# A change to a kernel

A Trainium2 kernel in raw Bass for eight cores. Each change is traced through the code before it is run; then its result is given, and at the end why.

## The inputs

From the reference program:

~~~python
D_MODEL = 1024
BATCH = 8
SEQ = 2048
DEPTH = 1
DEC_BATCH = 128
DEC_SEQ = 1
PAST_LEN = 16384
D_MIX = 2 * D_MODEL
SSD_WIDTH = (3 * D_MIX) // 4
SSD_HEAD_DIM = 64
SSD_HEADS = SSD_WIDTH // SSD_HEAD_DIM
SSD_GROUPS = 4
SSD_HEADS_PER_GROUP = SSD_HEADS // SSD_GROUPS
SSD_STATE = 64
SSD_CONV_W = 4
SSD_CHUNK = 128
CONV_DIM = SSD_WIDTH + 2 * SSD_GROUPS * SSD_STATE
POOL_WIDTH = D_MIX - SSD_WIDTH
POOL_WINDOWS = (2, 4, 8, 16)
POOL_GROUPS = len(POOL_WINDOWS)
POOL_GROUP_DIM = POOL_WIDTH // POOL_GROUPS
POOL_MAX = max(POOL_WINDOWS)
D_FF = 128 * ((8 * D_MODEL // 3 + 127) // 128)
FFN_CONV_W = 3
IN_COLS = SSD_WIDTH + CONV_DIM + SSD_HEADS + POOL_WIDTH
EPS = 1e-6
def setup_inputs(seed: int = 0) -> dict:
    key = jax.random.key(seed)
    ks = jax.random.split(key, 24)
    f32 = jnp.float32
    L = DEPTH
    def nrm(k, shape, scale):
        return jax.random.normal(k, shape, f32) * scale
    dt0 = jnp.exp(jax.random.uniform(ks[10], (L, SSD_HEADS), f32, math.log(1e-3), math.log(1e-1)))
    return {
        "x_prompt": nrm(ks[0], (BATCH, SEQ, D_MODEL), 1.0),
        "x_sample": nrm(ks[1], (DEC_BATCH, DEC_SEQ, D_MODEL), 1.0),
        "state_ssm": nrm(ks[2], (L, DEC_BATCH, SSD_HEADS, SSD_HEAD_DIM, SSD_STATE), 0.1),
        "state_conv": nrm(ks[3], (L, DEC_BATCH, SSD_CONV_W - 1, CONV_DIM), 1.0),
        "state_pool": nrm(ks[4], (L, DEC_BATCH, POOL_MAX - 1, POOL_WIDTH), 1.0),
        "state_ffn_conv": nrm(ks[5], (L, DEC_BATCH, FFN_CONV_W - 1, 2 * D_FF), 1.0),
        "norm1_w": 1.0 + nrm(ks[6], (L, D_MODEL), 0.02),
        "w_in": nrm(ks[7], (L, D_MODEL, IN_COLS), D_MODEL ** -0.5),
        "conv_w": nrm(ks[8], (L, SSD_CONV_W, CONV_DIM), SSD_CONV_W ** -0.5),
        "conv_b": nrm(ks[9], (L, CONV_DIM), 0.02),
        "dt_bias": dt0 + jnp.log(-jnp.expm1(-dt0)),
        "a_log": jnp.log(jax.random.uniform(ks[11], (L, SSD_HEADS), f32, 1.0, 16.0)),
        "d_skip": 1.0 + nrm(ks[12], (L, SSD_HEADS), 0.1),
        "ssd_norm_w": 1.0 + nrm(ks[13], (L, SSD_WIDTH), 0.02),
        "pool_w": nrm(ks[14], (L, POOL_GROUPS, POOL_GROUP_DIM, POOL_GROUP_DIM), POOL_GROUP_DIM ** -0.5),
        "pool_scale": 1.0 + nrm(ks[15], (L, POOL_WIDTH), 0.1),
        "w_out": nrm(ks[16], (L, D_MIX, D_MODEL), D_MIX ** -0.5),
        "norm2_w": 1.0 + nrm(ks[17], (L, D_MODEL), 0.02),
        "w_up": nrm(ks[18], (L, D_MODEL, 2 * D_FF), D_MODEL ** -0.5),
        "ffn_conv_w": nrm(ks[19], (L, FFN_CONV_W, 2 * D_FF), FFN_CONV_W ** -0.5),
        "ffn_conv_b": nrm(ks[20], (L, 2 * D_FF), 0.02),
        "w_down": nrm(ks[21], (L, D_FF, D_MODEL), D_FF ** -0.5),
        "final_norm_w": 1.0 + nrm(ks[22], (D_MODEL,), 0.02),
    }
~~~

## The kernel

This version passes the check below. Parts that the changes do not touch are left out, as marked.

~~~python
import contextlib
import numpy as np
import concourse.bass as bass
import concourse.mybir as mybir
from concourse.bass_utils import run_bass_kernel_spmd
F32 = mybir.dt.float32
BF16 = mybir.dt.bfloat16
AF = mybir.ActivationFunctionType
ALU = mybir.AluOpType
AX = mybir.AxisListType
NCORES = 8
D = 1024
SEQ = 2048
NS = 16
# ... lines 15 to 21 left out
DFF = 2816
# ... lines 23 to 25 left out
T2 = 512
NT1 = SEQ // T1
NT2 = SEQ // T2
NEGBIG = -30000.0
class Signal:
# ... lines 31 to 35 left out
    def did(self, *event):
        self.count += self.step
        self.table[event] = self.count
        return self.sem, self.step
    def after(self, *event):
        return self.sem, self.table.get(event, 1)
    def total(self):
        return self.sem, max(self.table.values(), default=1)
def bc(ap, shape):
    return ap.to_broadcast(list(shape))
def build_pass(table):
# ... lines 47 to 49 left out
    EI, EO = "ExternalInput", "ExternalOutput"
# ... lines 51 to 55 left out
    st_ffn = dram("st_ffn", [NS, 2, 2 * DFF], EI)
# ... lines 57 to 73 left out
    y_p = dram("y_p", [SEQ, D], EO)
    y_s = dram("y_s", [NS, D], EO)
# ... lines 76 to 81 left out
    ffn_p = dram("ffn_p", [2, 2 * DFF], EO)
    ffn_s = dram("ffn_s", [NS, 2, 2 * DFF], EO)
    x2s = dram("x2s", [SEQ + NS, D], "Internal")
# ... lines 85 to 89 left out
    st = contextlib.ExitStack()
    def signal(name, step=1):
        return Signal(nc, st, name, table, step)
    def sb(stack, name, shape, dt=F32):
        return stack.enter_context(nc.sbuf_tensor(name, list(shape), dt))
    ps = st.enter_context(nc.psum_tensor("ps", [128, 8, 512], F32))
    ident = sb(st, "ident", [128, 128])
    identb = sb(st, "identb", [128, 128], BF16)
    tri = sb(st, "tri", [128, 128])
    ones = sb(st, "ones", [128, 128])
    negtri = sb(st, "negtri", [128, 128], BF16)
    tri16 = sb(st, "tri16", [128, 128], BF16)
    vecA = sb(st, "vecA", [128, 112])
    vecB = sb(st, "vecB", [128, 176])
    a_bc = sb(st, "a_bc", [128, H])
    dtb_bc = sb(st, "dtb_bc", [128, H])
# ... lines 106 to 112 stand in the diff
    ssdw = vecA[:, 96:108]
    pscale = vecA[:, 108:112]
    def cw(k, c):
        return vecA[:, 16 + k * 16 + c:17 + k * 16 + c]
    def cb(c):
        return vecA[:, 80 + c:81 + c]
    def fw(k, c):
        return vecB[:, k * 44 + c:k * 44 + c + 1]
    def fb(c):
        return vecB[:, 132 + c:133 + c]
# ... lines 123 to 172 left out
    init_pool = signal("init_pool")
    init_dve = signal("init_dve")
    xin_ld = [signal(f"xin_ld{j}", 16) for j in range(2)]
    xres_ld = [signal(f"xres_ld{j}", 16) for j in range(2)]
    x2_st = [signal(f"x2_st{j}", 16) for j in range(2)]
    chan_bt = signal("chan_bt")
    win_edge = signal("win_edge")
# ... lines 180 to 187 stand in the diff
    f_hn_dve = signal("f_hn_dve")
    up_mm = signal("up_mm")
    up_act = signal("up_act")
    up_dve = signal("up_dve")
    up_pool = signal("up_pool")
    dn_mm = signal("dn_mm")
    dn_act = signal("dn_act")
    dn_dve = signal("dn_dve")
    stf_ld = signal("stf_ld", 16)
    stf_tr = signal("stf_tr")
    stf_dve = signal("stf_dve")
    smp_up_mm = signal("smp_up_mm")
    smp_up_act = signal("smp_up_act")
    smp_up_dve = signal("smp_up_dve")
    row_tr = signal("row_tr")
    row_act = signal("row_act")
    row_st = signal("row_st", 16)
# ... lines 205 to 207 left out
    tail_st = signal("tail_st", 16)
    ws = st.enter_context(contextlib.ExitStack())
    WA = sb(ws, "WA", [128, 8 * INC + 16 * D], BF16)
    w_in_sb = WA[:, 0:8 * INC].rearrange("p (k c) -> p k c", k=8)
    w_out_sb = WA[:, 8 * INC:8 * INC + 16 * D].rearrange("p (k c) -> p k c", k=16)
    pw16 = sb(ws, "pw16", [128, 4, 128], BF16)
    junk = sb(ws, "junk", [128, D], BF16)
# ... lines 215 to 220 stand in the diff
    zs = sb(sst, "zs", [NS, SSDW])
    Rs = sb(sst, "Rs", [128, 16, NS])
    stc_tok = sb(sst, "stc_tok", [48, CONVD])
    stcT = sb(sst, "stcT", [128, 16, NS, 3])
    accs = sb(sst, "accs", [128, 16, NS])
    tmps = sb(sst, "tmps", [128, 16, NS])
    xa_s = sb(sst, "xa_s", [128, 16, NS])
    xbc_tok = sb(sst, "xbc_tok", [NS, CONVD])
    raw_tok = sb(sst, "raw_tok", [NS, CONVD])
    vTs = sb(sst, "vTs", [128, 4, NS])
    v_tok = sb(sst, "v_tok", [NS, POOLW])
    stp_tok = [sb(sst, f"stp_tok{i}", [120, POOLW]) for i in range(2)]
# ... lines 233 to 258 left out
    with nc.Block() as block:
        @block.sync
        def _(e):
            for i, (dst, pieces) in enumerate(vec_pieces):
                if i:
                    e.wait_ge(*vec_tr.after(i - 1))
                r0 = 0
                for src, n in pieces:
                    e.dma_start(out=stage_v[r0:r0 + n, :], in_=src).then_inc(*vec_in[i].did(r0))
# ... lines 268 to 270 left out
            e.dma_start(out=D_bc[:], in_=d_skip.partition_broadcast(128)).then_inc(*bc_in.did("D"))
            e.dma_start(out=fnw_bc[:], in_=final_norm_w.partition_broadcast(128)).then_inc(*bc_in.did("fnw"))
# ... lines 273 to 275 left out
            e.dma_start(out=conv_s[:, 2, :], in_=raw_tok[:]).then_inc(*smp_out.did("conv"))
# ... lines 277 to 290 left out
            e.wait_ge(*spread_st.total())
# ... lines 292 to 310 left out
            e.dma_start(out=x2s[SEQ:SEQ + NS, :], in_=xs_in[:]).then_inc(*smp_out.did("x2"))
            e.wait_ge(*smp_out.total())
            for i in range(3):
                e.wait_ge(*hb_st[i].total())
        @block.gpsimd
        def _(e):
            e.memset(ident[:], 1.0).then_inc(*const_made.did("ident1"))
            e.wait_ge(*const_made.after("ident1"))
            e.affine_select(ident[:], ident[:], [[-1, 128]], ALU.is_equal, 0.0,
                            base=0, channel_multiplier=1).then_inc(*const_made.did("ident"))
# ... lines 321 to 354 left out
        def _(e):
            def rstd(col, n, rows, ev):
# ... lines 357 to 389 left out
            for g in range(4):
                e.wait_ge(*smp_pe.after("pool", g))
                e.activation(ycatTs[:, 12 + g, :], ps[:, 7, 64 + g * NS:64 + (g + 1) * NS], AF.Copy,
                             scale=pscale[:, g:g + 1]).then_inc(*smp_act.did("pool", g))
# ... lines 394 to 401 left out
            for g in range(4):
                if g:
                    e.wait_ge(*smp_act.after("ysq", g - 1))
                e.activation(junk[0:NS, 0:384], y_tok[:, g * 384:(g + 1) * 384], AF.Square,
                             accum_out=ssq4[0:NS, g:g + 1]).then_inc(*smp_act.did("ysq", g))
# ... lines 407 to 409 left out
            for g in range(4):
                e.activation(y_tok[:, g * 384:(g + 1) * 384], y_tok[:, g * 384:(g + 1) * 384], AF.Copy,
                             scale=ssq4[0:NS, g:g + 1]).then_inc(*smp_act.did("yn", g))
# ... lines 413 to 441 left out
            e.tensor_tensor(accs[:], Rs[:], bcw(3), ALU.mult).then_inc(*smp_dve.did("acc", 3))
# ... lines 443 to 447 left out
                e.tensor_tensor(tmps[:], stcT[:, :, :, k], bcw(k), ALU.mult).then_inc(*smp_dve.did("tap", k))
# ... lines 449 to 472 left out
            e.tensor_tensor(Tb[:, 0, :], B_r[:], C_r[:], ALU.mult).then_inc(*smp_dve.did("bc"))
# ... lines 474 to 626 left out
    CBANK = (3, 4, 7)
    SUMS = []
# ... lines 629 to 644 left out
    with nc.Block() as block:
# ... lines 646 to 985 left out
        def _(e):
# ... lines 987 to 993 left out
            for ti in range(NT1):
# ... lines 995 to 1000 left out
                for c in range(16):
                    R = Rst[c % 2]
# ... lines 1003 to 1005 left out
                    e.tensor_copy(R[:, 0:3], halo[:, c, :]).then_inc(*conv_pool.did(ti, c, "load"))
                    e.wait_ge(*conv_act.after(ti, c, "raw"))
                    e.wait_ge(*conv_pool.after(ti, c, "load"))
                    e.tensor_copy(halo[:, c, :], R[:, T1:T1 + 3]).then_inc(*conv_pool.did(ti, c, "save"))
# ... lines 1010 to 1027 left out
        def _(e):
            norm_tile(e, 0)
            for ti in range(NT1):
                for j in range(2):
# ... lines 1032 to 1034 left out
                    e.activation(dt_tok[:, j, :], dt_tok[:, j, :], AF.Ln, bias=1.0,
                                 scale=1.0).then_inc(*dt_act.did(ti, j, "dt"))
# ... lines 1037 to 1046 left out
                for c in range(16):
                    R = Rst[c % 2]
                    accp = ps[:, CBANK[c % 3], 0:T1]
# ... lines 1050 to 1060 left out
                for g in range(4):
                    e.wait_ge(*pool_mm.after(ti, g | 1))
                    e.activation(ycatT[:, 12 + g, :], ps[:, 5 + g // 2, (g % 2) * T1:(g % 2 + 1) * T1], AF.Copy,
                                 scale=pscale[:, g:g + 1]).then_inc(*win_act.did(ti, g))
# ... lines 1065 to 1075 left out
            for q in range(6):
                e.wait_ge(*tail_pe.after("state", q))
                e.activation(ybuf[:, q * 128:(q + 1) * 128], ps[:, q % 2, 0:128], AF.Copy).then_inc(*tail_act.did("state", q))
        @block.vector
        def _(e):
            for h in range(H):
                e.tensor_scalar(Dmat[:, h, :], ident[:], D_bc[:, h:h + 1], None, ALU.mult).then_inc(*init_dve.did(h))
            hn_evict(e, 0, (0, 1))
            for ti in range(NT1):
                for j in range(2):
                    e.wait_ge(*proj_mm.after(ti, "dt", 1))
                    e.tensor_tensor(dt_tok[:, j, :], ps[:, 2, j * 128:j * 128 + H], dtb_bc[:],
                                    ALU.add).then_inc(*dt_dve.did(ti, j))
                for c in range(16):
                    R = Rst[c % 2]
                    accp = ps[:, CBANK[c % 3], 0:T1]
                    e.wait_ge(*conv_act.after(ti, c, "tap"))
                    e.wait_ge(*conv_pool.after(ti, c, "load"))
                    for k in range(3):
                        if k:
                            e.wait_ge(*conv_dve.after(ti, c, k - 1))
                        e.scalar_tensor_tensor(accp, R[:, k:k + T1], cw(k, c), accp,
                                               ALU.mult, ALU.add).then_inc(*conv_dve.did(ti, c, k))
                    if c >= 2:
                        chan_evict(e, ti, c - 2)
                for g in range(4):
                    e.wait_ge(*win_pool.after(ti, "sum", LASTSUM[g]))
# ... lines 1103 to 1106 left out
                    if ti == 0:
# ... lines 1108 to 1111 left out
                        e.tensor_tensor(junkB[:, 0:n], WIN[g][:, 15:15 + n], invc[:, 0:n],
                                        ALU.mult).then_inc(*win_edge.did(g, "mean"))
# ... lines 1114 to 1122 left out
        def _(e):
            hn_transpose(e, 0, (0, 1))
            for ti in range(NT1):
# ... lines 1126 to 1144 left out
                for c in range(16):
                    col = SSDW + c * 128
                    if c >= 3:
                        e.wait_ge(*(chan_act.after(ti, c - 3, "silu")))
# ... lines 1149 to 1164 left out
            for q in range(4):
                if q < 2:
                    e.wait_ge(*ssd_dve.after(NT1 - 1, 1, "state", q))
                else:
                    e.wait_ge(*tail_act.after("conv", q - 2))
                e.wait_ge(*conv_pool.total())
                for i in range(4):
                    t = e.transpose(ps[0:3, 6 + q % 2, i * 128:(i + 1) * 128], halo[:, q * 4 + i, :], ident[:])
                t.then_inc(*tail_pe.did("conv", q))
            e.wait_ge(*tail_act.after("conv", 2))
            for i in range(4):
                t = e.transpose(ps[0:15, 6, i * 128:(i + 1) * 128], V[:, i, T1:T1 + 15], ident[:])
            t.then_inc(*tail_pe.did("pool"))
            for q in range(6):
                e.wait_ge(*(res_dve.after(NT1 - 1, 1, q) if q < 2 else tail_act.after("state", q - 2)))
                e.transpose(ps[:, q % 2, 0:128], H32[:, q * 128:(q + 1) * 128], ident[:]).then_inc(*tail_pe.did("state", q))
    pst.close()
    ws.close()
    fst = contextlib.ExitStack()
    w_up_sb = sb(fst, "w_up_sb", [128, 8, 2 * DFF], BF16)
    w_dn_sb = sb(fst, "w_dn_sb", [128, 22, D], BF16)
# ... lines 1186 to 1348 stand in the diff
            for b, (lo, hi) in enumerate(UPB):
                e.dma_start(out=w_up_sb[:, :, lo * 128:hi * 128],
                            in_=w_up_v[:, :, lo * 128:hi * 128]).then_inc(*w_up_in[b].did())
            for fc in range(22):
                e.dma_start(out=w_dn_sb[:, fc, :], in_=w_down[fc * 128:(fc + 1) * 128, :]).then_inc(*w_dn_in.did(fc))
            e.wait_ge(*halo2_made.after())
            for t in range(NT2):
# ... lines 1356 to 1504 stand in the diff
def build_nc():
    table = {}
    build_pass(table)
    return build_pass(table)
_NC_CACHE = {}
def kernel(x_prompt, x_sample, state_ssm, state_conv, state_pool, state_ffn_conv,
# ... lines 1511 to 1550 left out
    R = res.results
# ... lines 1552 to 1565 left out
~~~

## The check

Each version is built for the chip and then run in the instruction-level simulator with its race detector on. The run must end, and the outputs must be finite and agree with the reference within bounds. A version can fail by a data race, a semaphore race, a deadlock, NaN or inf, wrong values, a read of memory that it has not written, or a refusal by the build. The simulator fills memory that was never written with NaN and refuses most reads of bytes that still belong to an earlier tile.

## Change 1, to the kernel above

~~~diff
--- before.py
+++ after.py
@@ -106,7 +106,6 @@
     D_bc = sb(st, "D_bc", [128, H])
     fnw_bc = sb(st, "fnw_bc", [128, D])
     invc = sb(st, "invc", [128, 16])
-    stage_v = sb(st, "stage_v", [128, 128])
     eps_t = sb(st, "eps_t", [128, 1])
     n1w = vecA[:, 0:8]
     n2w = vecA[:, 8:16]
@@ -180,8 +179,8 @@
     halo2_made = signal("halo2_made")
     w_up_in = [signal(f"w_up_in{i}", 16) for i in range(12)]
     w_dn_in = signal("w_dn_in", 16)
-    xb_ld = [signal(f"xb_ld{j}", 16) for j in range(4)]
-    ag_ld = [signal(f"ag_ld{j}", 16) for j in range(2)]
+    xb_ld = [signal(f"xb_ld{j}", 16) for j in range(2)]
+    xr_ld = [signal(f"xr_ld{j}", 16) for j in range(2)]
     y_st = [signal(f"y_st{j}", 16) for j in range(2)]
     f_norm_act = signal("f_norm_act")
     f_hn_tr = signal("f_hn_tr")
@@ -215,6 +214,7 @@
     ssq = sb(ws, "ssq", [128, 8])
     ssq4 = sb(ws, "ssq4", [128, 4])
     sst = contextlib.ExitStack()
+    stage_v = sb(sst, "stage_v", [128, 128])
     xs_in = sb(sst, "xs_in", [NS, D])
     hnTs = sb(sst, "hnTs", [128, 8, NS], BF16)
     dt_s = sb(sst, "dt_s", [NS, H])
@@ -1186,163 +1186,186 @@
     w_up_v = w_up.rearrange("(k p) c -> p k c", p=128)
     halo2 = sb(fst, "halo2", [128, 44, 2])
     ssq2 = sb(fst, "ssq2", [128, 8])
-    xin2 = [sb(fst, f"xin2_{i}", [128, D]) for i in range(2)]
+    hn2T = sb(fst, "hn2T", [128, 8, T2], BF16)
+    hnS = sb(fst, "hnS", [128, 8, NS], BF16)
+    R = sb(fst, "R", [128, 4, 2 + T2])
+    A = sb(fst, "A", [128, 4, T2])
+    actT = sb(fst, "actT", [128, 22, T2], BF16)
+    actS = sb(fst, "actS", [128, 22, NS], BF16)
+    xb = sb(fst, "xb", [128, 2, D])
+    xr = sb(fst, "xr", [128, 2, D])
+    uraw = sb(fst, "uraw", [128, 44 * NS])
     junk2 = sb(fst, "junk2", [128, D], BF16)
-    hn2T = sb(fst, "hn2T", [128, 8, T2], BF16)
-    RR = sb(fst, "RR", [128, 4, 2 + T2])
-    xb = [xin2[0][:], xin2[1][:], RR[:, 0:2, :].rearrange("p a b -> p (a b)")[:, 0:D],
-          RR[:, 2:4, :].rearrange("p a b -> p (a b)")[:, 0:D]]
-    ag = [sb(fst, f"ag{i}", [128, T2]) for i in range(2)]
-    actT = sb(fst, "actT", [128, 22, T2], BF16)
-    stf_tok = sb(fst, "stf_tok", [32, 4 * 128])
-    stfT = sb(fst, "stfT", [128, 44, NS, 2])
-    uraw = sb(fst, "uraw", [128, 44, NS])
-    rst2 = sb(fst, "rst2", [16, 512])
+    stf_in = xr[:].rearrange("p a b -> p (a b)")[:, 0:11 * 128].rearrange("p (q c) -> p q c", q=11)
+    stfT = xb[:].rearrange("p a b -> p (a b)")[:, 0:44 * NS * 2]
+    stfV = stfT.rearrange("p (c b k) -> p c b k", c=44, b=NS)
+    Aflat = A[:].rearrange("p a b -> p (a b)")
+    SW = 22 * NS
+    accS = [Aflat[:, 0:SW], Aflat[:, SW:2 * SW]]
+    tmpS = Aflat[:, 2 * SW:3 * SW]
+    rows_s = Aflat[:, 3 * SW:3 * SW + 768].rearrange("p (i c) -> p i c", i=6)
+    rows_p = Aflat[:, 3 * SW + 768:3 * SW + 896]
     UPB = []
     for g4 in range(6):
         lo, hi = 4 * g4, min(22, 4 * g4 + 4)
         UPB += [(lo, hi), (22 + lo, 22 + hi)]
     up_block = {cc: b for b, (lo, hi) in enumerate(UPB) for cc in range(lo, hi)}
-    stf_flat = st_ffn.rearrange("b k c -> (b k) c")
-    SMP = NT2
-    def subtiles(t):
-        return [(0, NS)] if t == SMP else [(j, 128) for j in range(4)]
+    LAST = NT2 - 1
+    SJ = 4
+    def norm_blocks(t):
+        return [(j, 128) for j in range(4)] + ([(SJ, NS)] if t == LAST else [])
     def Rt(half, fc):
-        return RR[:, 2 * half + fc % 2, :]
-    def before3(t, fc):
-        return (t, fc - 3) if fc >= 3 else (t - 1, (21, 19, 20)[fc])
-    def half_cols(v, half):
-        return v[:, half * 22:(half + 1) * 22]
+        return R[:, 2 * half + fc % 2, :]
+    def At(half, fc):
+        return A[:, 2 * half + fc % 2, :]
+    def dn_bank(j):
+        return 6 if j % 2 == 0 else 4
+    def c3(v):
+        return v.rearrange("p (c b) -> p c b", c=22)
     with nc.Block() as block:
-        def load_tile(e, t):
-            if t == SMP:
-                for pc in range(11):
-                    if pc:
-                        e.wait_ge(*stf_tr.after(pc - 1))
-                    e.dma_start(out=stf_tok[:], in_=stf_flat[:, pc * 512:(pc + 1) * 512]).then_inc(*stf_ld.did(pc))
-            for j, nr in subtiles(t):
-                if t:
-                    if j < 2:
-                        e.wait_ge(*f_hn_tr.after(t - 1, j, 1))
-                    else:
-                        for fc in (20, 21):
-                            e.wait_ge(*up_dve.after(t - 1, fc, j - 2, 1))
-                            e.wait_ge(*up_pool.after(t - 1, fc, j - 2, "save"))
-                r0 = t * T2 + j * 128
-                e.dma_start(out=xb[j][0:nr, :], in_=x2s[r0:r0 + nr, :]).then_inc(*xb_ld[j].did(t))
-        def store_tile(e, t):
-            for j, nr in subtiles(t):
-                r0 = t * T2 + j * 128
-                for hh in range(2):
-                    if j:
-                        e.wait_ge(*y_st[hh].after(t, j - 1))
-                    elif t < SMP:
-                        e.wait_ge(*up_dve.after(t, 20 + hh, "act"))
-                    else:
-                        e.wait_ge(*(smp_up_dve.after("act") if hh == 0 else y_st[1].after(t - 1, 3)))
-                    e.dma_start(out=ag[hh][0:nr, :], in_=x2s[r0:r0 + nr, hh * 512:(hh + 1) * 512]).then_inc(*ag_ld[hh].did(t, j))
-                for hh in range(2):
-                    e.wait_ge(*dn_dve.after(t, j, hh, "y"))
-                    dst = (y_s if t == SMP else y_p[r0:r0 + nr, :])[:, hh * 512:(hh + 1) * 512]
-                    e.dma_start(out=dst, in_=ag[hh][0:nr, :]).then_inc(*y_st[hh].did(t, j))
-        def norm_rows(e, t):
-            for j, nr in subtiles(t):
-                sq = ssq2[0:nr, j:j + 1]
-                if j:
-                    e.wait_ge(*f_norm_act.after(t, j - 1, "xn"))
-                e.wait_ge(*xb_ld[j].after(t))
-                e.activation(junk2[0:nr, :], xb[j][0:nr, :], AF.Square, accum_out=sq).then_inc(*f_norm_act.did(t, j, "sq"))
-                e.wait_ge(*f_norm_act.after(t, j, "sq"))
-                e.activation(sq, sq, AF.Ln, scale=1.0 / D, bias=eps_t[0:nr, :]).then_inc(*f_norm_act.did(t, j, "ln"))
-                e.wait_ge(*f_norm_act.after(t, j, "ln"))
-                e.activation(sq, sq, AF.Exp, scale=-0.5).then_inc(*f_norm_act.did(t, j, "rstd"))
-                e.wait_ge(*f_norm_act.after(t, j, "rstd"))
-                e.activation(xb[j][0:nr, :], xb[j][0:nr, :], AF.Copy, scale=sq).then_inc(*f_norm_act.did(t, j, "xn"))
+        def load_rows(e, t, j):
+            n = 128 if j < SJ else NS
+            if j >= 2:
+                e.wait_ge(*f_hn_tr.after(t, j - 2, 1))
+            elif t:
+                e.wait_ge(*f_hn_tr.after(t - 1, j + 2, 1))
+            r0 = t * T2 + j * 128
+            e.dma_start(out=xb[0:n, j % 2, :], in_=x2s[r0:r0 + n, :]).then_inc(*xb_ld[j % 2].did(t, j))
+        def load_residual(e, t, j):
+            n = 128 if j < SJ else NS
+            if j >= 2:
+                e.wait_ge(*y_st[j % 2].after(t, j - 2))
+            elif t == LAST:
+                e.wait_ge(*stf_tr.after(10))
+            elif t:
+                e.wait_ge(*y_st[j].after(t - 1, j + 2))
+            r0 = t * T2 + j * 128
+            e.dma_start(out=xr[0:n, j % 2, :], in_=x2s[r0:r0 + n, :]).then_inc(*xr_ld[j % 2].did(t, j))
+        def store_rows(e, t, j):
+            n = 128 if j < SJ else NS
+            r0 = t * T2 + j * 128
+            e.wait_ge(*dn_dve.after(t, j, "y"))
+            e.dma_start(out=y_p[r0:r0 + n, :] if j < SJ else y_s, in_=xr[0:n, j % 2, :]).then_inc(*y_st[j % 2].did(t, j))
+        def norm_rows(e, t, j, n):
+            x, sq = xb[0:n, j % 2, :], ssq2[0:n, j:j + 1]
+            e.wait_ge(*xb_ld[j % 2].after(t, j))
+            e.activation(junk2[0:n, :], x, AF.Square, accum_out=sq).then_inc(*f_norm_act.did(t, j, "sq"))
+            e.wait_ge(*f_norm_act.after(t, j, "sq"))
+            e.activation(sq, sq, AF.Ln, scale=1.0 / D, bias=eps_t[0:n, :]).then_inc(*f_norm_act.did(t, j, "ln"))
+            e.wait_ge(*f_norm_act.after(t, j, "ln"))
+            e.activation(sq, sq, AF.Exp, scale=-0.5).then_inc(*f_norm_act.did(t, j, "rstd"))
+            e.wait_ge(*f_norm_act.after(t, j, "rstd"))
+            e.activation(x, x, AF.Copy, scale=sq).then_inc(*f_norm_act.did(t, j, "xn"))
+        def final_rstd(e, t, j):
+            n = 128 if j < SJ else NS
+            sq = ssq2[0:n, 5 + j % 2:6 + j % 2]
+            e.wait_ge(*dn_dve.after(t, j, "add", 1))
+            e.activation(junk2[0:n, :], xr[0:n, j % 2, :], AF.Square, accum_out=sq).then_inc(*dn_act.did(t, j, "sq"))
+            e.wait_ge(*dn_act.after(t, j, "sq"))
+            e.activation(sq, sq, AF.Ln, scale=1.0 / D, bias=eps_t[0:n, :]).then_inc(*dn_act.did(t, j, "ln"))
+            e.wait_ge(*dn_act.after(t, j, "ln"))
+            e.activation(sq, sq, AF.Exp, scale=-0.5).then_inc(*dn_act.did(t, j, "rstd"))
         def gate_silu(e, t, fc):
             e.wait_ge(*up_dve.after(t, fc, 0, 1))
-            if fc >= 2:
-                e.wait_ge(*up_dve.after(t, fc - 2, "act"))
-            elif t:
-                e.wait_ge(*y_st[fc].after(t - 1, 3))
-            e.activation(ag[fc % 2][:], ps[:, fc % 3, :], AF.Silu).then_inc(*up_act.did(t, fc, "silu"))
-        def final_sq(e, t):
-            for j, nr in subtiles(t):
-                for hh in range(2):
-                    e.wait_ge(*dn_dve.after(t, j, hh, "add"))
-                    if hh:
-                        e.wait_ge(*dn_act.after(t, j, 0))
-                    e.activation(junk2[0:nr, 0:512], ag[hh][0:nr, :], AF.Square,
-                                 accum_out=ssq2[0:nr, 4 + hh:5 + hh]).then_inc(*dn_act.did(t, j, hh))
-                sq = ssq2[0:nr, 6:7]
-                e.wait_ge(*dn_dve.after(t, j, "sum"))
-                e.activation(sq, sq, AF.Ln, scale=1.0 / D, bias=eps_t[0:nr, :]).then_inc(*dn_act.did(t, j, "ln"))
-                e.wait_ge(*dn_act.after(t, j, "ln"))
-                e.activation(sq, sq, AF.Exp, scale=-0.5).then_inc(*dn_act.did(t, j, "rstd"))
+            e.activation(At(0, fc), At(0, fc), AF.Silu).then_inc(*up_act.did(t, fc, "silu"))
         def gate_mult(e, t, fc):
             e.wait_ge(*up_act.after(t, fc, "silu"))
             e.wait_ge(*up_dve.after(t, fc, 1, 1))
-            e.tensor_tensor(actT[:, fc, :], ag[fc % 2][:], ps[:, 3 + fc % 3, :], ALU.mult).then_inc(*up_dve.did(t, fc, "act"))
-        def final_rows(e, t):
-            for j, nr in subtiles(t):
-                for hh in range(2):
-                    e.wait_ge(*ag_ld[hh].after(t, j))
-                    e.wait_ge(*dn_mm.after(t, j, hh))
-                    e.tensor_tensor(ag[hh][0:nr, :], ps[0:nr, 6 + hh, :], ag[hh][0:nr, :],
-                                    ALU.add).then_inc(*dn_dve.did(t, j, hh, "add"))
-                e.wait_ge(*dn_act.after(t, j, 1))
-                e.tensor_tensor(ssq2[0:nr, 6:7], ssq2[0:nr, 4:5], ssq2[0:nr, 5:6], ALU.add).then_inc(*dn_dve.did(t, j, "sum"))
-                e.wait_ge(*dn_act.after(t, j, "rstd"))
-                for hh in range(2):
-                    e.scalar_tensor_tensor(ag[hh][0:nr, :], ag[hh][0:nr, :], ssq2[0:nr, 6:7],
-                                           fnw_bc[0:nr, hh * 512:(hh + 1) * 512], ALU.mult,
-                                           ALU.mult).then_inc(*dn_dve.did(t, j, hh, "y"))
-        def hn_evict2(e, t):
-            for j, nr in subtiles(t):
-                for half in range(2):
-                    e.wait_ge(*f_hn_tr.after(t, j, half))
-                    e.tensor_tensor(hn2T[:, half * 4:half * 4 + 4, j * 128:j * 128 + nr],
-                                    ps[:, 6 + half, 0:4 * nr].rearrange("p (k t) -> p k t", k=4),
-                                    bc(n2w[:, half * 4:half * 4 + 4].unsqueeze(2), [128, 4, nr]),
-                                    ALU.mult).then_inc(*f_hn_dve.did(t, j, half))
-        def hn_transpose2(e, t):
-            for j, nr in subtiles(t):
-                e.wait_ge(*f_norm_act.after(t, j, "xn"))
-                for half in range(2):
-                    if j:
-                        e.wait_ge(*f_hn_dve.after(t, j - 1, half))
-                    elif t:
-                        e.wait_ge(*dn_dve.after(t - 1, 3, half, "add"))
-                    for q in range(4):
-                        kc = half * 4 + q
-                        tr = e.transpose(ps[:, 6 + half, q * nr:(q + 1) * nr], xb[j][0:nr, kc * 128:(kc + 1) * 128],
-                                         ident[0:nr, 0:nr])
-                    tr.then_inc(*f_hn_tr.did(t, j, half))
-        def down(e, t):
-            for j, nr in subtiles(t):
-                for hh in range(2):
-                    if j:
-                        e.wait_ge(*dn_dve.after(t, j - 1, hh, "add"))
-                    else:
-                        e.wait_ge(*f_hn_dve.after(t, 0 if t == SMP else 3, hh))
-                    for fc in range(22):
-                        m = e.matmul(ps[0:nr, 6 + hh, :], actT[:, fc, j * 128:j * 128 + nr], w_dn_sb[:, fc, hh * 512:(hh + 1) * 512],
-                                     start=fc == 0, stop=fc == 21)
-                    m.then_inc(*dn_mm.did(t, j, hh))
+            e.tensor_tensor(actT[:, fc, :], At(0, fc), At(1, fc), ALU.mult).then_inc(*up_dve.did(t, fc, "act"))
+        def tap(e, t, fc, half, k):
+            cc = 22 * half + fc
+            if k == 0:
+                e.wait_ge(*up_act.after(t, fc, half, "tap"))
+                e.wait_ge(*up_pool.after(t, fc, half, "load"))
+            else:
+                e.wait_ge(*up_dve.after(t, fc, half, 0))
+            e.scalar_tensor_tensor(At(half, fc), Rt(half, fc)[:, k:k + T2], fw(k, cc), At(half, fc),
+                                   ALU.mult, ALU.add).then_inc(*up_dve.did(t, fc, half, k))
+        def hn_evict2(e, t, j, n):
+            dst = hn2T[:, :, j * 128:j * 128 + n] if j < SJ else hnS[:]
+            for half in range(2):
+                e.wait_ge(*f_hn_tr.after(t, j, half))
+                e.tensor_tensor(dst[:, half * 4:half * 4 + 4, :],
+                                ps[:, 2 * (j % 2) + half, 0:4 * n].rearrange("p (k t) -> p k t", k=4),
+                                bc(n2w[:, half * 4:half * 4 + 4].unsqueeze(2), [128, 4, n]),
+                                ALU.mult).then_inc(*f_hn_dve.did(t, j, half))
+        def residual_rows(e, t, j):
+            n = 128 if j < SJ else NS
+            e.wait_ge(*xr_ld[j % 2].after(t, j))
+            for hh in range(2):
+                e.wait_ge(*dn_mm.after(t, j, hh))
+                e.tensor_tensor(xr[0:n, j % 2, hh * 512:(hh + 1) * 512], ps[0:n, dn_bank(j) + hh, :],
+                                xr[0:n, j % 2, hh * 512:(hh + 1) * 512], ALU.add).then_inc(*dn_dve.did(t, j, "add", hh))
+        def final_rows(e, t, j):
+            n = 128 if j < SJ else NS
+            e.wait_ge(*dn_act.after(t, j, "rstd"))
+            e.scalar_tensor_tensor(xr[0:n, j % 2, :], xr[0:n, j % 2, :], ssq2[0:n, 5 + j % 2:6 + j % 2], fnw_bc[0:n, :],
+                                   ALU.mult, ALU.mult).then_inc(*dn_dve.did(t, j, "y"))
+        def hn_transpose2(e, t, j, n):
+            e.wait_ge(*f_norm_act.after(t, j, "xn"))
+            for half in range(2):
+                b = 2 * (j % 2) + half
+                if j >= 2:
+                    e.wait_ge(*f_hn_dve.after(t, j - 2, half))
+                elif t:
+                    e.wait_ge(*up_act.after(t - 1, 20 + half, j, "tap"))
+                for q in range(4):
+                    kc = half * 4 + q
+                    tr = e.transpose(ps[:, b, q * n:(q + 1) * n], xb[0:n, j % 2, kc * 128:(kc + 1) * 128], ident[0:n, 0:n])
+                tr.then_inc(*f_hn_tr.did(t, j, half))
+        def down(e, t, j):
+            n = 128 if j < SJ else NS
+            for hh in range(2):
+                b = dn_bank(j) + hh
+                if j >= 2:
+                    e.wait_ge(*dn_dve.after(t, j - 2, "add", hh))
+                elif t == LAST and j == 1:
+                    e.wait_ge(*smp_up_dve.after(hh, "tap", 2))
+                elif t and t < LAST:
+                    e.wait_ge(*dn_dve.after(t - 1, j + 2, "add", hh))
+                if j == SJ:
+                    e.wait_ge(*smp_up_dve.after("act"))
+                for fc in range(22):
+                    if j == 0 and hh == 0 and fc >= 16:
+                        e.wait_ge(*up_dve.after(t, fc, "act"))
+                    m = e.matmul(ps[0:n, b, :], actT[:, fc, j * 128:j * 128 + n] if j < SJ else actS[:, fc, :],
+                                 w_dn_sb[:, fc, hh * 512:(hh + 1) * 512], start=fc == 0, stop=fc == 21)
+                m.then_inc(*dn_mm.did(t, j, hh))
         @block.sync
         def _(e):
-            load_tile(e, 0)
+            for j in range(4):
+                load_rows(e, 0, j)
             for t in range(NT2):
-                load_tile(e, t + 1)
-                store_tile(e, t)
-            store_tile(e, SMP)
-            for r in range(22):
-                e.wait_ge(*row_act.after(r))
-                dst, n = (ffn_s[:, 1, :], NS) if r < 11 else (ffn_p, 2)
-                e.dma_start(out=dst[:, r % 11 * 512:(r % 11 + 1) * 512], in_=rst2[0:n, :]).then_inc(*row_st.did(r))
+                if t < LAST:
+                    load_rows(e, t + 1, 0)
+                    load_rows(e, t + 1, 1)
+                else:
+                    for j in range(2):
+                        e.wait_ge(*y_st[j].after(t - 1, j + 2))
+                    for c in range(4):
+                        e.dma_start(out=stf_in[c * 32:(c + 1) * 32],
+                                    in_=st_ffn.rearrange("b k (q c p) -> c (b k) q p", c=4, p=128)[c]).then_inc(*stf_ld.did(c))
+                load_residual(e, t, 0)
+                load_residual(e, t, 1)
+                for j in range(4):
+                    if t < LAST and j + 2 < len(norm_blocks(t + 1)):
+                        load_rows(e, t + 1, j + 2)
+                    store_rows(e, t, j)
+                    if j < 2 or (t == LAST and j == 2):
+                        load_residual(e, t, j + 2)
+                if t == LAST:
+                    e.wait_ge(*row_act.after("s", 1))
+                    for i in range(6):
+                        n = min(8, 44 - 8 * i)
+                        e.dma_start(out=ffn_s[:, 1, i * 1024:i * 1024 + n * 128].rearrange("b (c p) -> c b p", c=n),
+                                    in_=rows_s[0:n * NS, i, :]).then_inc(*row_st.did(i))
+                    e.wait_ge(*row_act.after("p"))
+                    e.dma_start(out=ffn_p.rearrange("k (c p) -> c k p", c=44), in_=rows_p[0:88, :]).then_inc(*row_st.did("p"))
+                    store_rows(e, t, SJ)
             e.wait_ge(*row_st.total())
             e.wait_ge(*ffn_old_st.total())
-            for hh in range(2):
-                e.wait_ge(*y_st[hh].total())
+            for j in range(2):
+                e.wait_ge(*y_st[j].total())
         @block.gpsimd
         def _(e):
             e.memset(halo2[:], 0.0).then_inc(*halo2_made.did())
@@ -1356,149 +1379,164 @@
                 for fc in range(22):
                     for half in range(2):
                         cc = 22 * half + fc
-                        R = Rt(half, fc)
-                        if fc < 2:
-                            e.wait_ge(*f_hn_tr.after(t, 3, 1))
-                        else:
+                        if fc >= 2:
                             e.wait_ge(*up_dve.after(t, fc - 2, half, 1))
                             e.wait_ge(*up_pool.after(t, fc - 2, half, "save"))
+                        elif t:
+                            e.wait_ge(*up_dve.after(t - 1, 20 + fc, half, 1))
                         if t:
                             e.wait_ge(*up_pool.after(t - 1, fc, half, "save"))
-                        e.tensor_copy(R[:, 0:2], halo2[:, cc, :]).then_inc(*up_pool.did(t, fc, half, "load"))
+                        e.tensor_copy(Rt(half, fc)[:, 0:2], halo2[:, cc, :]).then_inc(*up_pool.did(t, fc, half, "load"))
                         e.wait_ge(*up_act.after(t, fc, half, "raw"))
                         e.wait_ge(*up_pool.after(t, fc, half, "load"))
-                        e.tensor_copy(halo2[:, cc, :], R[:, T2:T2 + 2]).then_inc(*up_pool.did(t, fc, half, "save"))
+                        e.tensor_copy(halo2[:, cc, :], Rt(half, fc)[:, T2:T2 + 2]).then_inc(*up_pool.did(t, fc, half, "save"))
         @block.scalar
         def _(e):
-            norm_rows(e, 0)
+            for j in range(4):
+                norm_rows(e, 0, j, 128)
             for t in range(NT2):
                 for fc in range(22):
                     for half in range(2):
                         cc = 22 * half + fc
-                        accp = ps[:, 3 * half + fc % 3, :]
+                        accp = ps[:, 2 * half + fc % 2, :]
                         e.wait_ge(*up_mm.after(t, fc, half))
-                        if fc >= 2:
-                            e.wait_ge(*up_dve.after(t, fc - 2, half, 1))
-                            e.wait_ge(*up_pool.after(t, fc - 2, half, "save"))
+                        if fc >= 2 or t:
+                            before = (t, fc - 2) if fc >= 2 else (t - 1, 20 + fc)
+                            e.wait_ge(*up_pool.after(*before, half, "save"))
+                            e.wait_ge(*up_dve.after(*before, "act"))
                         e.activation(Rt(half, fc)[:, 2:2 + T2], accp, AF.Copy).then_inc(*up_act.did(t, fc, half, "raw"))
-                        e.activation(accp, accp, AF.Identity, scale=fw(2, cc),
+                        e.activation(At(half, fc), accp, AF.Identity, scale=fw(2, cc),
                                      bias=fb(cc)).then_inc(*up_act.did(t, fc, half, "tap"))
                     if fc:
                         gate_silu(e, t, fc - 1)
                 gate_silu(e, t, 21)
-                norm_rows(e, t + 1)
-                final_sq(e, t)
+                if t < LAST:
+                    norm_rows(e, t + 1, 0, 128)
+                    for j in range(4):
+                        if j < 3:
+                            norm_rows(e, t + 1, j + 1, 128)
+                        elif t + 1 == LAST:
+                            norm_rows(e, t + 1, SJ, NS)
+                        final_rstd(e, t, j)
             for half in range(2):
                 e.wait_ge(*smp_up_mm.after(half))
-                e.activation(half_cols(uraw, half), ps[:, 3 * half, 0:22 * NS].rearrange("p (c b) -> p c b", c=22),
-                             AF.Copy).then_inc(*smp_up_act.did(half))
+                e.activation(uraw[:, half * SW:(half + 1) * SW], ps[:, 4 + half, 0:SW], AF.Copy).then_inc(*smp_up_act.did(half))
             e.wait_ge(*smp_up_dve.after(0, "conv"))
-            e.wait_ge(*y_st[0].after(NT2 - 1, 3))
-            e.activation(ag[0][:, 0:22 * NS], RR[:, 0, 0:22 * NS], AF.Silu).then_inc(*smp_up_act.did("silu"))
-            final_sq(e, SMP)
+            e.activation(accS[0], accS[0], AF.Silu).then_inc(*smp_up_act.did("silu"))
+            final_rstd(e, LAST, 0)
+            for b in range(2):
+                e.wait_ge(*row_tr.after("s", b))
+                w = 512 if b == 0 else 256
+                e.activation(rows_s[:, 4 * b:4 * b + w // 128, :].rearrange("p i c -> p (i c)"), ps[:, b, 0:w],
+                             AF.Copy).then_inc(*row_act.did("s", b))
+            e.wait_ge(*row_tr.after("p"))
+            e.activation(rows_p[0:88, :], ps[0:88, 2, 0:128], AF.Copy).then_inc(*row_act.did("p"))
             e.dma_start(out=ffn_s[:, 0, :], in_=st_ffn[:, 1, :]).then_inc(*ffn_old_st.did())
-            for r in range(22):
-                n = NS if r < 11 else 2
-                e.wait_ge(*row_tr.after(r))
-                if r:
-                    e.wait_ge(*row_st.after(r - 1))
-                e.activation(rst2[0:n, :], ps[0:n, 6 + r % 11 % 2, :], AF.Copy).then_inc(*row_act.did(r))
+            for j in range(1, 5):
+                final_rstd(e, LAST, j)
         @block.vector
         def _(e):
-            hn_evict2(e, 0)
+            for j in range(4):
+                hn_evict2(e, 0, j, 128)
             for t in range(NT2):
+                if t == LAST:
+                    for i in range(3):
+                        w = (512, 512, 384)[i]
+                        e.wait_ge(*stf_tr.after((3, 7, 10)[i]))
+                        e.tensor_copy(stfT[:, i * 512:i * 512 + w], ps[:, 4 + i, 0:w]).then_inc(*stf_dve.did(i))
                 for fc in range(22):
-                    for half in range(2):
-                        cc = 22 * half + fc
-                        accp = ps[:, 3 * half + fc % 3, :]
-                        e.wait_ge(*up_act.after(t, fc, half, "tap"))
-                        e.wait_ge(*up_pool.after(t, fc, half, "load"))
-                        for k in range(2):
-                            if k:
-                                e.wait_ge(*up_dve.after(t, fc, half, 0))
-                            e.scalar_tensor_tensor(accp, Rt(half, fc)[:, k:k + T2], fw(k, cc), accp,
-                                                   ALU.mult, ALU.add).then_inc(*up_dve.did(t, fc, half, k))
+                    tap(e, t, fc, 0, 0)
+                    tap(e, t, fc, 1, 0)
+                    tap(e, t, fc, 0, 1)
+                    tap(e, t, fc, 1, 1)
                     if fc:
                         gate_mult(e, t, fc - 1)
                 gate_mult(e, t, 21)
-                if t == NT2 - 1:
-                    for pc in range(11):
-                        e.wait_ge(*stf_tr.after(pc))
-                        e.tensor_copy(stfT[:, pc * 4:pc * 4 + 4, :, :].rearrange("p c b k -> p c (b k)"),
-                                      ps[:, 4 + pc % 2, 0:128].rearrange("p (c x) -> p c x", c=4)).then_inc(*stf_dve.did(pc))
-                final_rows(e, t)
-                hn_evict2(e, t + 1)
-            e.wait_ge(*up_pool.total())
-            e.wait_ge(*stf_dve.total())
+                if t < LAST:
+                    for j in range(4):
+                        residual_rows(e, t, j)
+                        hn_evict2(e, t + 1, j, 128)
+                        if j == 3 and t + 1 == LAST:
+                            hn_evict2(e, t + 1, SJ, NS)
+                        if j:
+                            final_rows(e, t, j - 1)
+                    final_rows(e, t, 3)
+            e.wait_ge(*up_dve.after(LAST, 21, "act"))
             for half in range(2):
-                src = ps[:, 3 * half, 0:22 * NS].rearrange("p (c b) -> p c b", c=22)
-                acc = RR[:, 2 * half, 0:22 * NS].rearrange("p (c b) -> p c b", c=22)
-                tmp = RR[:, 2 * half + 1, 0:22 * NS].rearrange("p (c b) -> p c b", c=22)
                 def wb(k):
-                    return bc(half_cols(vecB[:, k * 44:(k + 1) * 44], half).unsqueeze(2), [128, 22, NS])
+                    return bc(vecB[:, k * 44 + half * 22:k * 44 + half * 22 + 22].unsqueeze(2), [128, 22, NS])
+                acc = c3(accS[half])
                 e.wait_ge(*smp_up_act.after(half))
-                e.tensor_tensor(acc, src, wb(2), ALU.mult).then_inc(*smp_up_dve.did(half, "tap", 2))
+                e.tensor_tensor(acc, c3(ps[:, 4 + half, 0:SW]), wb(2), ALU.mult).then_inc(*smp_up_dve.did(half, "tap", 2))
                 e.wait_ge(*smp_up_dve.after(half, "tap", 2))
                 e.tensor_tensor(acc, acc, wb(3), ALU.add).then_inc(*smp_up_dve.did(half, "bias"))
                 for k in range(2):
                     e.wait_ge(*smp_up_dve.after(half, "acc" if k else "bias"))
-                    e.tensor_tensor(tmp, half_cols(stfT, half)[:, :, :, k], wb(k), ALU.mult).then_inc(*smp_up_dve.did(half, "tap", k))
+                    e.tensor_tensor(c3(tmpS), stfV[:, half * 22:(half + 1) * 22, :, k], wb(k),
+                                    ALU.mult).then_inc(*smp_up_dve.did(half, "tap", k))
                     e.wait_ge(*smp_up_dve.after(half, "tap", k))
-                    e.tensor_tensor(acc, acc, tmp, ALU.add).then_inc(*smp_up_dve.did(*((half, "acc") if k == 0 else (half, "conv"))))
+                    e.tensor_tensor(acc, acc, c3(tmpS), ALU.add).then_inc(*smp_up_dve.did(*((half, "acc") if k == 0 else (half, "conv"))))
+            residual_rows(e, LAST, 0)
             e.wait_ge(*smp_up_act.after("silu"))
             e.wait_ge(*smp_up_dve.after(1, "conv"))
-            e.tensor_tensor(actT[:, :, 0:NS], ag[0][:, 0:22 * NS].rearrange("p (c b) -> p c b", c=22),
-                            RR[:, 2, 0:22 * NS].rearrange("p (c b) -> p c b", c=22), ALU.mult).then_inc(*smp_up_dve.did("act"))
-            final_rows(e, SMP)
+            e.tensor_tensor(actS[:].rearrange("p c b -> p (c b)"), accS[0], accS[1], ALU.mult).then_inc(*smp_up_dve.did("act"))
+            for j in range(1, 5):
+                residual_rows(e, LAST, j)
+                final_rows(e, LAST, j - 1)
+            final_rows(e, LAST, SJ)
         @block.tensor
         def _(e):
-            hn_transpose2(e, 0)
+            for j in range(4):
+                hn_transpose2(e, 0, j, 128)
             for t in range(NT2):
+                if t == LAST:
+                    e.wait_ge(*stf_ld.total())
+                    for q in range(11):
+                        if q % 4 == 0:
+                            e.wait_ge(*dn_dve.after(t - 1, 2 if q == 8 else 3, "add", q // 4 % 2))
+                        e.transpose(ps[:, 4 + q // 4, q % 4 * 128:(q % 4 + 1) * 128], stf_in[:, q, :],
+                                    ident[:]).then_inc(*stf_tr.did(q))
+                    e.wait_ge(*f_hn_dve.after(t, SJ, 1))
                 e.wait_ge(*f_hn_dve.after(t, 3, 1))
                 for fc in range(22):
                     for half in range(2):
                         cc = 22 * half + fc
                         if t == 0:
                             e.wait_ge(*w_up_in[up_block[cc]].after())
-                        if t or fc >= 3:
-                            if half == 0:
-                                e.wait_ge(*up_act.after(*before3(t, fc), "silu"))
-                            else:
-                                e.wait_ge(*up_dve.after(*before3(t, fc), "act"))
+                        if fc >= 2:
+                            e.wait_ge(*up_act.after(t, fc - 2, half, "tap"))
                         for kc in range(8):
-                            m = e.matmul(ps[:, 3 * half + fc % 3, :], w_up_sb[:, kc, cc * 128:(cc + 1) * 128], hn2T[:, kc, :],
+                            m = e.matmul(ps[:, 2 * half + fc % 2, :], w_up_sb[:, kc, cc * 128:(cc + 1) * 128], hn2T[:, kc, :],
                                          start=kc == 0, stop=kc == 7)
                         m.then_inc(*up_mm.did(t, fc, half))
-                if t == NT2 - 1:
-                    for pc in range(11):
-                        e.wait_ge(*stf_ld.after(pc))
-                        e.wait_ge(*(stf_dve.after(pc - 2) if pc >= 2 else up_dve.after(t, 19 + pc, "act")))
-                        for q in range(4):
-                            tr = e.transpose(ps[:, 4 + pc % 2, q * 32:(q + 1) * 32], stf_tok[0:32, q * 128:(q + 1) * 128],
-                                             ident[0:32, 0:32])
-                        tr.then_inc(*stf_tr.did(pc))
+                    if t == LAST:
+                        if fc == 0:
+                            e.wait_ge(*stf_dve.total())
+                        for half in range(2):
+                            cc = 22 * half + fc
+                            for kc in range(8):
+                                m = e.matmul(ps[:, 4 + half, fc * NS:(fc + 1) * NS], w_up_sb[:, kc, cc * 128:(cc + 1) * 128],
+                                             hnS[:, kc, :], start=kc == 0, stop=kc == 7)
+                            if fc == 21:
+                                m.then_inc(*smp_up_mm.did(half))
                 if t == 0:
                     e.wait_ge(*w_dn_in.total())
-                e.wait_ge(*up_dve.after(t, 21, "act"))
-                down(e, t)
-                hn_transpose2(e, t + 1)
-            e.wait_ge(*f_hn_dve.after(SMP, 0, 1))
-            e.wait_ge(*up_act.after(NT2 - 1, 21, "silu"))
-            for half in range(2):
-                for fc in range(22):
-                    cc = 22 * half + fc
-                    for kc in range(8):
-                        m = e.matmul(ps[:, 3 * half, fc * NS:(fc + 1) * NS], w_up_sb[:, kc, cc * 128:(cc + 1) * 128],
-                                     hn2T[:, kc, 0:NS], start=kc == 0, stop=kc == 7)
-                m.then_inc(*smp_up_mm.did(half))
-            e.wait_ge(*smp_up_dve.after("act"))
-            down(e, SMP)
-            for r in range(22):
-                n, src = (NS, uraw) if r < 11 else (2, halo2)
-                e.wait_ge(*(dn_dve.after(SMP, 0, r, "add") if r < 2 else row_act.after(r - 2 if r % 11 >= 2 else r - 1)))
-                for q in range(4):
-                    tr = e.transpose(ps[0:n, 6 + r % 11 % 2, q * 128:(q + 1) * 128], src[:, r % 11 * 4 + q, :], ident[:])
-                tr.then_inc(*row_tr.did(r))
+                for j in range(4):
+                    down(e, t, j)
+                    if t < LAST:
+                        hn_transpose2(e, t + 1, j, 128)
+                        if j == 3 and t + 1 == LAST:
+                            hn_transpose2(e, t + 1, SJ, NS)
+                    elif j == 0:
+                        e.wait_ge(*smp_up_act.after(1))
+                        for i in range(6):
+                            w = min(128, 44 * NS - i * 128)
+                            tr = e.transpose(ps[0:w, i // 4, i % 4 * 128:(i % 4 + 1) * 128], uraw[:, i * 128:i * 128 + w], ident[:])
+                            if i in (3, 5):
+                                tr.then_inc(*row_tr.did("s", i // 4))
+                        e.wait_ge(*up_pool.total())
+                        e.transpose(ps[0:88, 2, 0:128], halo2[:].rearrange("p c k -> p (c k)"), ident[:]).then_inc(*row_tr.did("p"))
+            down(e, LAST, SJ)
     fst.close()
     st.close()
     return nc
~~~

### Trace

1. Hunks in order.
   - `stage_v` leaves the `st` stack, and a later hunk opens it on `sst`.
   - Signals: `xb_ld` goes from 4 to 2, `ag_ld` goes, `xr_ld` comes.
   - FFN buffers: `hnS, R, A, actS, xb, xr` come; `stf_in`, `stfT`, `accS`, `tmpS`, `rows_s`, `rows_p` are views of `xr`, `xb` and `A`.
   - Helpers and sync queue are rewritten: residuals in `xr`, sample rows as block `SJ=4` of tile 3.
   - Pool/ACT/DVE: taps accumulate in SBUF `A`. PSUM: up and norm use banks 0-3, down 4-7, state and sample up 4-6, rows 0-2.
   - PE: down projection and next-tile transposes interleave.

2. Space. The `fst` sum in bytes per partition is 90112+45056 weights, 352+32, `hn2T` 8192, `hnS` 256, `R` 8224, `A` 8192, `actT` 22528, `actS` 704, `xb` 8192, `xr` 8192, `uraw` 2816, `junk2` 2048: 204896. The printed `st` tensors are 2304 (six constants), 448+704, 3×96 (H=24), 4096, 64, 4: 7908. The total is 212804. The Trainium skill gives about 208 KiB usable, 212992. The margin is small, under 200 bytes, and smaller if `eps_t` is padded to 32. The 512 bytes of `stage_v` would have overrun it. It fits, provided no left-out line adds an `st` tensor. The printed users of `stage_v` are in the first block, where `sst` also holds `xs_in`.

3. Up banks. `accp = ps[:, 2*half+fc%2]` is now read only by ACT (`raw`, then `tap`). PE at fc≥2 waits `up_act(t, fc-2, half, "tap")`, which is enough. At fc 0 and 1 the banks last held norm transposes; PE waits `f_hn_dve(t,3,1)`, and on tile 3 also `(t,SJ,1)`. The reverse: for j<2 the transpose uses bank 2j+half and waits `up_act(t-1, 20+half, j, "tap")`; up bank 2·j+(20+half)%2 is the same bank. Closed.

4. `A` and `R` slots. ACT at fc waits `save` and `act` of fc-2, or of (t-1, 20+fc). DVE `act(fc-2)` follows both halves' taps of fc-2, so all readers of R and A are finished. Cycle? DVE issues `act(fc-2)` after taps fc-1; it needs silu(fc-2). ACT's order is raw/tap fc-1, silu fc-2, raw/tap fc. No cycle. Pool's load writes columns 0:2 after `up_dve(...,half,1)` of the slot's former user, and raw writes 2:514; disjoint.

5. Does `down` read unwritten `actT` for fc<16? Only fc≥16 waits on `up_dve(t,fc,"act")`. Before it, PE waited `up_act(t,19,1,"tap")`, and ACT waited `up_dve(t,17,"act")` before that tap. So chunks 0-17 are ordered and 16-21 waited. Overwriting `actT` at t+1 needs `up_mm(t+1)`, which PE signals after down(t,3). `hn2T` is overwritten only after `f_hn_tr(t+1,0)`, behind every up matmul of t. Closed.

6. Down banks: j=0 uses 6,7; j=1 4,5; j=2 6,7; j=3 4,5; SJ 6,7. j≥2 waits add(j-2). For 0<t<3 j<2 waits add(t-1,j+2). Tile 3, j=1 waits `smp_up_dve(hh,"tap",2)`, and DVE had waited `smp_up_act(hh)` before that read, so both readers of bank 4+hh are done. Tile 3, j=0 has no wait: bank 6 held state chunk 2, covered by `stf_dve.total()`; bank 7 held down(2,2), covered by the earlier wait on add(2,3). State transposes wait add 3/0, 3/1, 2/0 for banks 4, 5, 6. Closed.

7. Sync queue for t=2. It issues rows (3,0),(3,1), residuals 0,1, then rows (3,2), store 0, residual 2, rows (3,3), store 1, residual 3, rows (3,4), store 2, store 3. Store 0 needs `final_rows(0)`, after residual 1 and evict (3,1): inputs loaded already. Store 1 needs evict (3,2): rows loaded. Store 2 needs evict (3,SJ), ahead of `final_rows(2)` on DVE; rows (3,4) precede store 2. ACT does norm j+1 before `final_rstd(j)`, with matching loads. On tile 3, residual 4 is issued after store 2 and before store 3, whose `final_rows(3)` follows residual add 4. No deadlock.

8. Shared DMA semaphores. Could two loads share `xb_ld[0]` in flight? Load j waits `f_hn_tr(t,j-2,1)`, proving the former load landed. `xr_ld` waits `y_st` of the slot; at tile 3 it waits `stf_tr(10)`, behind the `y_st` waits. A second `y_st` store depends on a reload that waited the first. `stf_ld` and `row_st` have several in flight but are waited only by total. Closed.

9. State alias. Writing `stf_in` into `xr` waits both last stores. Row c·32+(b,k) holds chunk q·4+c, so transposed column q·128+c·32+2b+k matches `stfV`; widths 512+512+384=1408. DVE writes `stfT` into `xb` after evicting (3,3) and (3,SJ), so PE's reads are over. DVE's own `stf_dve.total()` wait is removed; is its later read a same-engine race? PE waits that total before sample matmul fc 0, then signals `smp_up_mm`, ACT signals `smp_up_act`, and DVE waits it before the first sample tap. Ordered by a chain.

10. Sample part. `accS` 0:704, `tmpS` 704:1056, `rows_s` 1056:1824, `rows_p` 1824:1952 fit A's 2048. Each `start` clears written bits of bank 4 or 5, not data, per the Trainium skill on PSUM; earlier column groups are finished, so sums survive. `tmpS` reuse waits bias or acc, no earlier in count than its last reader.

11. Row output. Transpose i=5 fills 64 partitions, while ACT copies 128 from bank 1; the rest holds older up-matmul data, finite, and the DMA takes `n*NS`=64 rows. Partition c·16+b matches `"b (c p) -> c b p"`; row 2c+k matches `ffn_p`. The DMA pairs [8,16,128] with [128,128]: same count and order, but whether the builder asks for equal ranks is not printed. ACT's waits do not cycle: residual add (3,0) precedes DVE's wait on silu, and down(3,0) precedes the row transposes.

12. Same-engine scratch. Every Square into `junk2` is followed by a wait on itself, so the dropped inter-block wait costs nothing. `ssq2` columns 5,6 are rewritten after add(j+2), which follows `final_rows(j)` on DVE. New operands are legal: Pool touches only SBUF, DVE adds take one PSUM input, and operands start at partition 0.

13. No fault follows from the printed lines. The riskiest new access is PE's read of `actT` chunks 0-15 without a direct wait, closed by `e.wait_ge(*up_dve.after(*before, "act"))` on ACT. Remaining doubt is the small space margin and the row DMA's unequal ranks. The forecast is a pass.

Verdict before the run: it passes the check (chance of passing: 77 in 100).

### Result

The version passed the check. It also gave the right result on a Trainium2 chip.

## Why change 1 passed

A near version failed with a data race:

~~~text
RaceCondition: Single-core race (core 0)
READ(actT) without proper synchronization with prior op WRITE(actT) which is DVE instruction #1476, but this READ is only synchronized with DVE instructions through #1471.
Prior Instruction I-17074 : DVE TensorTensor out=[dt.bfloat16@actT_set+9216:[[11264, 128], [1, 512]]] in=[dt.float32@A_set:[[2048, 128], [1, 512]], dt.float32@A_set+1024:[[2048, 128], [1, 512]]] op=AluOpType.mult  update:S[up_dve]++1
[cut]
~~~

From that version to this one:

~~~diff
--- before.py
+++ after.py
@@ -1327,5 +1327,5 @@
                     e.wait_ge(*smp_up_dve.after("act"))
                 for fc in range(22):
-                    if j == 0 and hh == 0 and fc >= 20:
+                    if j == 0 and hh == 0 and fc >= 16:
                         e.wait_ge(*up_dve.after(t, fc, "act"))
                     m = e.matmul(ps[0:n, b, :], actT[:, fc, j * 128:j * 128 + n] if j < SJ else actS[:, fc, :],
~~~

The likeliest place to break is `down`, which reads `actT[:, fc, ...]` without waiting for the whole gate loop to end.

PE's last wait on ACT before it, at up chunk 21, is `up_act.after(t, 19, half, "tap")`. ACT had waited `e.wait_ge(*up_dve.after(*before, "act"))` with `before` (t, 17) ahead of that tap. So act(0) to act(17) are ordered by this chain, and act(18) to act(21) need waits of their own. `fc >= 16` gives them.

The near version's message fits to the instruction. Offset 9216 at 512 elements a chunk is chunk 18. DVE issues four taps between act(17) and act(18), so act(18) is five instructions later: #1476 against "through #1471". With `fc >= 20`, chunks 18 and 19 were read with no wait. A bound of 18 should suffice too; not run.

The deciding rule comes from the code and the message: a read is ordered only behind the DVE increments that a chain of waits reaches.

The trace in hindsight. Step 5 decided it: "chunks 0-17 are ordered and 16-21 waited". The message confirms its boundary exactly.

Step 2's total, 212804 bytes, recounts correctly but rested on left-out lines adding no `st` tensor. The build's success shows that the tensors fit. Step 11 left open whether the row DMA's unequal ranks are accepted; the pass settles that.

To carry over. When a full wait before a consuming loop is replaced by per-chunk waits, follow the consumer's last wait back through the other engines to the last chunk it covers, and check that the explicit waits begin no later than the next one.
